# A change to a kernel

A Trainium2 kernel in raw Bass. Each change is traced through the code before it is run; then its result is given, and at the end why.

## The inputs

From the reference program:

~~~python
D_MODEL = 1024
BATCH = 1
SEQ = 512
DEPTH = 2
DEC_BATCH = 8
DEC_SEQ = 1
PAST_LEN = 4096
PAGE_SIZE = 128
DN_HEADS = 4
DN_DK = 128
DN_DV = 128
CONV_W = 4
DN_CHUNK = 64
ATT_HEADS = 8
KV_HEADS = 2
HEAD_DIM = 64
IDX_HEADS = 4
IDX_DIM = 64
TOPK_MAX = 256
ROPE_THETA = 500000.0
ROT_FRACTION = 4
Q_BLOCK = 128
MEM_LEN = 256
MEM_HEADS = 4
MEM_HEAD_DIM = 128
N_KEYS = 128
N_EXPERTS = N_KEYS * N_KEYS
PEER_HEADS = 8
PEER_QDIM = 256
PEER_TOPK = 16
PEER_BLOCK = 128
NORM_EPS = 1e-6
DN_QK_W = DN_HEADS * DN_DK
DN_V_W = DN_HEADS * DN_DV
CONV_DIM = 2 * DN_QK_W + DN_V_W
ATT_Q_W = ATT_HEADS * HEAD_DIM
ATT_KV_W = KV_HEADS * HEAD_DIM
IDX_Q_W = IDX_HEADS * IDX_DIM
MEM_W = MEM_HEADS * MEM_HEAD_DIM
IN_SPLITS = (CONV_DIM, DN_V_W, DN_HEADS, DN_HEADS, ATT_Q_W, ATT_KV_W, ATT_KV_W, IDX_Q_W, IDX_DIM, IDX_HEADS, D_MODEL, D_MODEL)
N_IN = CONV_DIM + DN_V_W + 2 * DN_HEADS + ATT_Q_W + 2 * ATT_KV_W + IDX_Q_W + IDX_DIM + IDX_HEADS + 2 * D_MODEL
F32 = jnp.float32
~~~

The reference program's inputs, by name, type and shape:

~~~text
x_prompt: float32 [1, 512, 1024]
x_sample: float32 [8, 1, 1024]
cache_k: float32 [320, 128, 2, 2, 64]
cache_v: float32 [320, 128, 2, 2, 64]
cache_kidx: float32 [320, 128, 2, 64]
state_conv: float32 [2, 8, 3, 1536]
state_delta: float32 [2, 8, 4, 128, 128]
cache_mem_k: float32 [2, 8, 256, 4, 128]
cache_mem_v: float32 [2, 8, 256, 4, 128]
page_table: int32 [8, 32]
mem_prompt: float32 [1, 256, 1024]
norm_mix: float32 [2, 1024]
w_in: float32 [2, 1024, 5196]
dn_conv_w: float32 [2, 4, 1536]
dn_a_log: float32 [2, 4]
dn_dt_bias: float32 [2, 4]
dn_norm: float32 [2, 128]
w_dn_up: float32 [2, 512, 1024]
w_att_up: float32 [2, 512, 1024]
w_o: float32 [2, 1024, 1024]
norm_mem_q: float32 [2, 1024]
norm_mem_kv: float32 [2, 1024]
w_mq: float32 [2, 1024, 512]
w_mk: float32 [2, 1024, 512]
w_mv: float32 [2, 1024, 512]
w_mo: float32 [2, 512, 1024]
norm_ffn: float32 [2, 1024]
peer_wq: float32 [2, 1024, 2048]
peer_keys: float32 [2, 8, 2, 128, 128]
peer_u: float32 [2, 16384, 1024]
peer_v: float32 [2, 16384, 1024]
norm_final: float32 [1024]
~~~

## The kernel

This version passes the check below. Parts that the changes do not touch are left out, as marked.

~~~python
from contextlib import contextmanager, ExitStack
import numpy as np
import concourse.bass as bass
from concourse import mybir
FP32 = mybir.dt.float32
FP32R = mybir.dt.float32r
I32 = mybir.dt.int32
U32 = mybir.dt.uint32
ALU = mybir.AluOpType
ACT = mybir.ActivationFunctionType
AX = mybir.AxisListType
ds = bass.ds
P = 128
D = 1024
KD = D // P
T = 512
# ... lines 17 to 20 left out
TOK = T + B
TOKP = NT * P
PAST, PAGE = 4096, 128
PAGES = PAST // PAGE
# ... lines 25 to 37 left out
NK = 128
# ... lines 39 to 56 left out
def host_constants():
# ... lines 58 to 60 left out
    cols["ident"] = (p == f)
# ... lines 62 to 103 left out
def in_order(eng, sem):
    count = [0]
    def step(ins):
        count[0] += 1
        ins.then_inc(sem, 1)
        eng.wait_ge(sem, count[0])
    return step
def norm_transposed(g, src, tiles, gains, dst):
    nc = g.nc
    with ExitStack() as ctx:
        gain = ctx.enter_context(g.buffer("gain", [P, 1, KD], FP32))
# ... lines 115 to 122 left out
        with nc.Fori(0, tiles) as i:
            with stage(g, "squared", "rooted", "vec", "turned") as (block, squared, rooted, vec, turned):
# ... lines 125 to 144 left out
                def _(pe):
                    pe.wait_ge(vec, 3)
                    for k in range(KD):
                        last = nc.tensor.transpose(g.ps[:, k // 4, (k % 4) * P:(k % 4 + 1) * P],
                                                   xn[:, k * P:(k + 1) * P], g.ident)
                    last.then_inc(turned, 1)
def linear(g, name, weights, nk, nw, chunks, groups, only=None):
# ... lines 152 to 160 left out
    with stage(g, name + "_w0", name + "_w1", "v_full", "a_full", "v_free", "a_free") as (
            block, w0, w1, v_full, a_full, v_free, a_free):
# ... lines 163 to 166 left out
        def _(sp):
            for u in range(2):
                sp.dma_start(wbuf(u), weights(u)).then_inc(w_in[u], 16)
            if chunks > 2:
                with sp.Fori(1, chunks // 2) as it:
                    for u in range(2):
# ... lines 173 to 175 left out
                        else:
                            sp.wait_ge(a_full, (it - 1) * n_a + len(through) - sum(through))
                        sp.dma_start(wbuf(u), weights(it * 2 + u)).then_inc(w_in[u], 16)
        @block.tensor
        def _(pe):
            with pe.Fori(0, chunks // 2) as it:
                at_v = at_a = 0
                for u in range(2):
                    pe.wait_ge(w_in[u], it * 16 + 16)
                    for n, (parts, _) in enumerate(groups(it * 2 + u, wbuf(u))):
# ... lines 186 to 188 left out
                        else:
                            slot, full, free, total, at = 2 + at_a % 2, a_full, a_free, n_a, at_a
                            at_a += 1
                        pe.wait_ge(free, it * total + (at + 1))
                        for side, (lhs, rhs, rows, width) in enumerate(parts):
# ... lines 194 to 197 left out
        def drain(eng, mine, full, free, total, first, kind):
            eng.sem_inc(free, 2)
            with eng.Fori(0, chunks // 2) as it:
                at = 0
                for u in range(2):
                    for n, (parts, evac) in enumerate(groups(it * 2 + u, wbuf(u))):
                        if to_vector[u * count + n] != mine:
                            continue
                        slot = first + at % 2
                        eng.wait_ge(full, it * total + (at + 1))
# ... lines 208 to 215 left out
        if n_a:
            @block.scalar
            def _(act):
                drain(act, False, a_full, a_free, n_a, 2, "scalar")
def copy(g, kind, dst, src):
    if kind == "vector":
        return g.nc.vector.tensor_copy(dst, src)
    return g.nc.scalar.copy(dst, src)
# ... lines 224 to 227 left out
def token_major(g, name, weights, lhs, nk, nw, chunks, evac, only=None, tiles=NT):
# ... lines 229 to 232 left out
def channel_major(g, name, weights, rhs, nk, nw, chunks, evac, only=None, side=True, width=T):
    def groups(j, w):
        out = []
        for m in range(nw // P):
            parts = [(lambda k, m=m: w[:, k, m * P:(m + 1) * P], lambda k: rhs[:, k, 0:width], P, width)]
            if side:
                parts.append((lambda k, m=m: w[:, k, m * P:(m + 1) * P], lambda k: rhs[:, k, T:TOK], P, B))
# ... lines 240 to 242 left out
def convolution(g, l, d, conv):
    nc = g.nc
    S0 = CW - 1 + T
    with ExitStack() as ctx:
# ... lines 247 to 249 left out
        sig = ctx.enter_context(g.buffer("sig", [P, CC, TOK], FP32))
        win = cin[:, :, S0:S0 + B * CW].rearrange("p c (b w) -> p c b w", w=CW)
        with stage(g, "past_in", "turned", "zeroed") as (block, past_in, turned, zeroed):
# ... lines 253 to 260 left out
            def _(pe):
                pe.wait_ge(past_in, 32)
                for c in range(CC):
                    last = nc.tensor.transpose(g.ps[:, 0, c * 24:(c + 1) * 24], past[:, c * P:(c + 1) * P],
                                               g.ident[0:24, 0:24])
# ... lines 266 to 273 left out
        def evac(kind, c, main, side):
            copy(g, kind, cin[:, ds(c, 1), CW - 1:S0].rearrange("p a n -> p (a n)"), main)
            return copy(g, kind, win[:, ds(c, 1), :, CW - 1].rearrange("p a b -> p (a b)"), side)
        channel_major(g, "conv", weight_rows(d["w_in"], l, 0, KD, 0, 384), g.ht, KD, 384, 4, evac)
        with stage(g, "stored", "vec", "squashed") as (block, stored, vec, squashed):
# ... lines 279 to 290 left out
            def _(dve):
                step = in_order(dve, vec)
                for c in range(CC):
                    def srcs(w):
                        return (cin[:, c, w:w + T], win[:, c, :, w])
                    for part, lo, hi in ((0, 0, T), (1, T, TOK)):
# ... lines 297 to 307 left out
def delta_features(g, l, d, conv, kn, vn, gb):
    nc = g.nc
    gg, beta = gb[:, :, 0:H], gb[:, :, H:2 * H]
    with ExitStack() as ctx:
        sq = ctx.enter_context(g.buffer("sq2", [P, 2, TOK], FP32))
        rt = ctx.enter_context(g.buffer("rt", [P, 2, TOK], FP32))
# ... lines 314 to 316 left out
        with stage(g, "squared", "summed", "epsed", "rooted", "vec") as (block, squared, summed, epsed, rooted, vec):
# ... lines 318 to 328 left out
            def _(pe):
                for c in range(2 * H):
# ... lines 331 to 334 left out
                    nc.tensor.matmul(g.ps[:, 2 + c % 2, 0:B], g.ones, sq[:, c % 2, T:TOK], start=True,
                                     stop=True).then_inc(summed, 1)
            @block.vector
            def _(dve):
                step = in_order(dve, vec)
                for c in range(2 * H):
                    dve.wait_ge(summed, c + 1)
                    nc.vector.tensor_scalar(rt[:, c % 2, 0:T], g.ps[:, c % 2, :], EPS, None, ALU.add)
                    nc.vector.tensor_scalar(rt[:, c % 2, T:TOK], g.ps[:, 2 + c % 2, 0:B], EPS, None,
# ... lines 344 to 349 left out
        with stage(g, "par_in", "vec", "act_done", "turned", "copied") as (block, par_in, vec, act_done, turned, copied):
# ... lines 351 to 355 left out
            def _(sp):
                for n, v in enumerate((d["dn_a_log"], d["dn_dt_bias"])):
# ... lines 358 to 388 left out
            def _(pe):
                for n in range(2 * TT):
                    if n >= 2:
                        pe.wait_ge(copied, n - 1)
                    for h in range(H):
                        last = nc.tensor.transpose(g.ps[:, n % 2, h * P:(h + 1) * P],
                                                   conv[:, (1 + n // TT) * H + h, (n % TT) * P:(n % TT + 1) * P], g.ident)
                    last.then_inc(turned, 1)
def delta_prompt(g, l, d, conv, kn, vn, gb, o_all):
    nc = g.nc
    W = H * P
    with ExitStack() as ctx:
# ... lines 401 to 404 left out
        S, gbc, d1, e1, e2, low, lowT, lev, M, MT, Pm, aq, r, vnew, vs, t1 = (
            sb(n) for n in ("S", "gbc", "d1", "e1", "e2", "low", "lowT", "lev", "M", "MT", "Pm", "aq", "r", "vnew", "vs", "t1"))
# ... lines 407 to 420 left out
        with nc.Fori(0, TT) as c:
# ... lines 422 to 426 left out
            with stage(g, "vec", "grams", "sums", "exps", "level_p", "level_m", "state_read", "solved",
# ... lines 428 to 431 left out
                def _(dve):
# ... lines 433 to 440 left out
                    step(nc.vector.tensor_copy(M[:], mask(g.ident)))
                    step(nc.vector.tensor_copy(MT[:], mask(g.ident)), "started")
                    dve.wait_ge(sums, 1)
                    step(nc.vector.tensor_copy(gc[:], g.ps[:, 1, 0:2 * H]))
                    step(nc.vector.tensor_tensor(dif[:], gc[:, H:2 * H], gc[:, 0:H], ALU.subtract), "gc")
                    step(nc.vector.tensor_tensor(d1[:], bank(0), over(gc[:, 0:H]), ALU.subtract))
# ... lines 447 to 458 left out
                    for s in range(7):
# ... lines 460 to 463 left out
                        step(nc.vector.tensor_tensor(M[:], M[:], bank(6), ALU.subtract))
                        step(nc.vector.tensor_tensor(MT[:], MT[:], bank(7), ALU.subtract), f"M{s}")
# ... lines 466 to 468 left out
                    step(nc.vector.tensor_tensor(r[:], r[:], t1[:], ALU.subtract), "rhs")
# ... lines 470 to 479 left out
                def _(act):
                    nc.scalar.copy(qk[:], conv[:, 0:2 * H, ds(c * P, P)])
                    nc.scalar.copy(kc[:], kn[:, ds(c, 1), :, :].rearrange("p a h n -> p (a h) n")).then_inc(fetched, 1)
# ... lines 483 to 489 left out
                def _(pe):
# ... lines 491 to 502 left out
                    for h in range(H):
                        last = nc.tensor.transpose(bank(4)[:, h, :], low[:, h, :], g.ident)
# ... lines 505 to 524 left out
def delta_sample(g, l, d, conv, gb, o_all):
    nc = g.nc
    N = B * H
    with ExitStack() as ctx:
        def sb(name, *shape):
            return ctx.enter_context(g.buffer(name, shape, FP32))
        S = sb("states", P, N, DK)
# ... lines 532 to 544 left out
        def cols(first):
            return conv[:, first:first + H, T:TOK].rearrange("p h b -> p b h")
        with stage(g, "states_in", "ab_out", "ab_in", "exped", "stored") as (
# ... lines 548 to 561 left out
            def _(act):
                act.wait_ge(ab_in, 16)
                nc.scalar.activation(eg[:], ab[:, :, 0:H], ACT.Exp)
                nc.scalar.copy(bb[:], ab[:, :, H:2 * H])
# ... lines 566 to 571 left out
        with stage(g, "vec", "multiplied", "turned", "outer", "o_turned", "stored") as (
# ... lines 573 to 577 left out
            def _(dve):
# ... lines 579 to 582 left out
                step(nc.vector.tensor_tensor(t1[:], vv[:], t1[:], ALU.subtract))
# ... lines 584 to 590 left out
                step(nc.vector.tensor_tensor(ud[:], rows[:, 1:2, :].to_broadcast([N, N, DK]),
                                             g.ident[0:N, 0:N].unsqueeze(2).to_broadcast([N, N, DK]), ALU.mult))
# ... lines 593 to 599 left out
            def _(pe):
# ... lines 601 to 605 left out
                nc.tensor.transpose(g.ps[0:N, 2, 0:P], kq[:, :, 0], g.ident)
                nc.tensor.transpose(g.ps[0:N, 2, P:2 * P], u[:], g.ident).then_inc(turned, 1)
                for h in range(H):
                    last = nc.tensor.transpose(g.ps[0:B, 3, h * P:(h + 1) * P], o[:, h, :], g.ident)
# ... lines 610 to 620 left out
def turn_tokens(g, src, dst, tiles):
    nc = g.nc
    with stage(g, "turned", "copied") as (block, turned, copied):
        @block.tensor
        def _(pe):
            for t in range(tiles):
                if t >= 2:
                    pe.wait_ge(copied, t - 1)
                for k in range(4):
                    last = nc.tensor.transpose(g.ps[:, t % 2, k * P:(k + 1) * P], src(t, k), g.ident)
                last.then_inc(turned, 1)
        @block.scalar
        def _(act):
            for t in range(tiles):
                act.wait_ge(turned, t + 1)
                nc.scalar.copy(dst[:, :, t * P:(t + 1) * P],
# ... lines 637 to 672 left out
def rotary(g, l, d):
    nc = g.nc
    with ExitStack() as ctx:
        tmp = ctx.enter_context(g.buffer("rot", [P, 4, NT, AH + KV, HALF], FP32))
        with stage(g, "vec", "stored") as (block, vec, stored):
            @block.vector
            def _(dve):
                step = in_order(dve, vec)
                for first, heads in ((N_Q, AH + KV), (N_QI, IH + 1)):
                    v = g.nat[:, :, first:first + heads * HD].rearrange("p t (h e) -> p t h e", e=HD)
# ... lines 683 to 685 left out
                    for t in range(NT):
                        for n, (x, y) in enumerate(((x1, cos), (x2, sin), (x2, cos), (x1, sin))):
                            step(nc.vector.tensor_tensor(tmp[:, n, t, 0:heads, :], x[:, t], y[:, t], ALU.mult))
                        step(nc.vector.tensor_tensor(x1[:, t], tmp[:, 0, t, 0:heads, :], tmp[:, 1, t, 0:heads, :], ALU.subtract))
# ... lines 690 to 704 left out
def sparse_prompt(g, l, d, oat):
    nc = g.nc
    with ExitStack() as ctx:
# ... lines 708 to 712 left out
        with stage(g, "turned", "copied") as (block, turned, copied):
            @block.tensor
            def _(pe):
                for n, c0 in enumerate((N_K, N_K + HD, N_KI)):
                    for t in range(TT):
                        last = nc.tensor.transpose(g.ps[0:HD, n, t * P:(t + 1) * P], g.nat[:, t, c0:c0 + HD], g.ident)
                    last.then_inc(turned, 1)
            @block.vector
            def _(dve):
                for n, dst in enumerate((kT[:, 0, :], kT[:, 1, :], kiT[:])):
                    dve.wait_ge(turned, n + 1)
                    nc.vector.tensor_copy(dst, g.ps[0:HD, n, :])
        with ExitStack() as inner:
# ... lines 726 to 742 left out
            with nc.Fori(0, TT) as qt:
                with stage(g, "fetched", "turned", "back", "scored", "relued", "vec", "multiplied", "shifted", "exped",
# ... lines 745 to 748 left out
                    def _(act):
                        def cols(c0, w):
                            return g.nat[:, ds(qt, 1), c0:c0 + w].rearrange("p a n -> p (a n)")
                        nc.scalar.copy(qc[:], cols(N_Q, AH * HD))
                        nc.scalar.copy(qic[:], cols(N_QI, IH * ID))
                        nc.scalar.mul(wic[:], cols(N_WI, IH), IH ** -0.5).then_inc(fetched, 1)
                        act.wait_ge(turned, 1)
                        for b in range(2):
                            nc.scalar.copy(qT[:, 4 * b:4 * b + 4, :].rearrange("p h n -> p (h n)"), g.ps[0:HD, b, :])
                        nc.scalar.copy(qiT[:].rearrange("p h n -> p (h n)"), g.ps[0:ID, 2, :]).then_inc(back, 1)
# ... lines 759 to 761 left out
                        for h in range(AH):
# ... lines 763 to 766 left out
                            nc.scalar.copy(pT[:, h % 2, :, :].rearrange("p k n -> p (k n)"),
                                           g.ps[:, 4 + h % 2, :]).then_inc(p_back, 1)
                    @block.tensor
                    def _(pe):
                        pe.wait_ge(fetched, 1)
                        for h in range(AH):
                            nc.tensor.transpose(g.ps[0:HD, h // 4, (h % 4) * P:(h % 4 + 1) * P],
                                                qc[:, h * HD:(h + 1) * HD], g.ident)
                        for h in range(IH):
                            last = nc.tensor.transpose(g.ps[0:ID, 2, h * P:(h + 1) * P], qic[:, h * ID:(h + 1) * ID], g.ident)
# ... lines 777 to 786 left out
                        for h in range(AH):
# ... lines 788 to 790 left out
                            for k in range(TT):
                                last = nc.tensor.transpose(g.ps[:, 4 + h % 2, k * P:(k + 1) * P],
                                                           pr[:, h % 2, k * P:(k + 1) * P], g.ident)
# ... lines 794 to 855 left out
def sparse_sample(g, l, d, oat):
    nc = g.nc
    GRP = 4
    NG = PAGES // GRP
    HALVES = TOPK_S // P
    KEYS = PAST + 8
    with ExitStack() as ctx:
# ... lines 863 to 873 left out
        with ExitStack() as inner:
# ... lines 875 to 884 left out
            with stage(g, "vec", "turned", "w_out", "w_in", "cleared") as (block, vec, turned, w_out, w_in, cleared):
# ... lines 886 to 915 left out
                def _(pe):
                    pe.wait_ge(vec, 9)
                    for x in range(4):
                        nc.tensor.transpose(g.ps[:, 0, x * B:(x + 1) * B], q4[:, x, :], g.ident[0:B, 0:B])
                    for h in range(IH):
                        last = nc.tensor.transpose(g.ps[:, 1, h * B:(h + 1) * B],
                                                   qi2[:, h].rearrange("b a e -> b (a e)"), g.ident[0:B, 0:B])
                    last.then_inc(turned, 1)
            with stage(g, "ki_in0", "ki_in1", "turned", "back", "dotted", "relued", "weighed", "kept") as (
                    block, ki_in0, ki_in1, turned, back, dotted, relued, weighed, kept):
                ki_in = (ki_in0, ki_in1)
                def load(eng, c, u, q):
                    for b in range(q * (B // 2), (q + 1) * (B // 2)):
                        for pg in range(GRP):
                            page = eng.value_load(g.pages[0:1, ds(c * GRP + (b * PAGES + pg), 1)],
                                                  min_val=0, max_val=d["cache_kidx"].shape[0] - 1)
                            eng.dma_start(ki[:, u, b * GRP + pg, :],
# ... lines 933 to 935 left out
                def _(sp):
# ... lines 937 to 939 left out
                    with sp.Fori(1, NG // 2) as it:
# ... lines 941 to 945 left out
                def _(pe):
                    with pe.Fori(0, NG // 2) as it:
                        for u in range(2):
# ... lines 949 to 956 left out
                            for b in range(B):
                                for a in range(GRP // 2):
                                    pair = ki[:, u, b * GRP + 2 * a:b * GRP + 2 * a + 2, :]
                                    last = nc.tensor.transpose(g.ps[:, b % 2, a * P:(a + 1) * P],
                                                               pair.rearrange("p n e -> p (n e)"), g.ident)
# ... lines 962 to 969 left out
                def _(act):
                    with act.Fori(0, NG // 2) as it:
                        for n in range(2 * B):
                            act.wait_ge(turned, it * (2 * B) + (n + 1))
                            nc.scalar.copy(kiT[:, n % 2].rearrange("p a s -> p (a s)"),
                                           g.ps[:, n % 2, 0:GRP * P // 2]).then_inc(back, 1)
                @block.vector
                def _(dve):
                    with dve.Fori(0, NG // 2) as it:
# ... lines 979 to 989 left out
        with ExitStack() as inner:
# ... lines 991 to 997 left out
            with stage(g, "vec") as (block, vec):
                @block.vector
                def _(dve):
# ... lines 1001 to 1013 left out
                    with dve.Fori(0, TOPK_S // 8) as r:
# ... lines 1015 to 1026 left out
            with stage(g, "table_in", "turned", "vec") as (block, table_in, turned, vec):
# ... lines 1028 to 1032 left out
                def _(pe):
                    for x in range(HALVES):
                        last = nc.tensor.transpose(g.ps[:, 0, x * B:(x + 1) * B], pos[:, x * P:(x + 1) * P], g.ident[0:B, 0:B])
# ... lines 1036 to 1057 left out
        with ExitStack() as inner:
# ... lines 1059 to 1069 left out
            with stage(g, "new_in", "vec") as (block, new_in, vec):
# ... lines 1071 to 1084 left out
                def _(dve):
# ... lines 1086 to 1089 left out
                    for a, buf in enumerate((ks, vs)):
# ... lines 1091 to 1096 left out
            with stage(g, "turned", "back", "multiplied") as (block, turned, back, multiplied):
                @block.tensor
                def _(pe):
# ... lines 1100 to 1106 left out
                    for n in range(B // 2):
                        for i in range(2 * HALVES):
                            last = nc.tensor.transpose(g.ps[:, n % 2, i * P:(i + 1) * P],
                                                       ks[:, 2 * n + i // HALVES, i % HALVES, :], g.ident)
# ... lines 1111 to 1115 left out
                def _(act):
                    for n in range(B // 2):
                        act.wait_ge(turned, n + 1)
                        nc.scalar.copy(ksT[:, n % 2, :], g.ps[:, n % 2, :]).then_inc(back, 1)
# ... lines 1120 to 1122 left out
            with stage(g, "turned", "back", "out_ready") as (block, turned, back, out_ready):
                @block.tensor
                def _(pe):
                    for x in range(HALVES):
                        last = nc.tensor.transpose(g.ps[:, 0, x * B * AH:(x + 1) * B * AH], sc[:, x * P:(x + 1) * P],
                                                   g.ident[0:B * AH, 0:B * AH])
# ... lines 1129 to 1140 left out
                def _(dve):
# ... lines 1142 to 1144 left out
                    for half in range(2):
                        nc.vector.tensor_copy(
                            oat[half * HD:(half + 1) * HD, :, T:TOK],
                            g.ps[half * HD:(half + 1) * HD, 1, 0:B * AH].rearrange("p (b k a) -> p a k b", k=4, a=2)[:, half])
def merge(g, l, d, ot, oat):
    nc = g.nc
    with ExitStack() as ctx:
        gate = ctx.enter_context(g.buffer("gate", [P, 2 * KD, TOK], FP32))
        def squash(kind, m, main, side):
            nc.scalar.activation(gate[:, ds(m, 1), 0:T].rearrange("p a n -> p (a n)"), main, ACT.Sigmoid)
            return nc.scalar.activation(gate[:, ds(m, 1), T:TOK].rearrange("p a n -> p (a n)"), side, ACT.Sigmoid)
        channel_major(g, "gates", weight_rows(d["w_in"], l, 0, KD, C_G, 512), g.ht, KD, 512, 4, squash, only="scalar")
        for w, src, first in ((d["w_dn_up"], ot, 0), (d["w_att_up"], oat, KD)):
            def scale(kind, m, main, side):
                v = gate[:, ds(m + first, 1), :].rearrange("p a n -> p (a n)")
                nc.vector.tensor_tensor(v[:, 0:T], v[:, 0:T], main, ALU.mult)
                return nc.vector.tensor_tensor(v[:, T:TOK], v[:, T:TOK], side, ALU.mult)
            channel_major(g, "up", weight_rows(w, l, 0, H, 0, 512), src, H, 512, 2, scale, only="vector")
        with stage(g, "added") as (block, added):
            @block.vector
            def _(dve):
                nc.vector.memset(g.ht[:, :, TOK:TOKP], 0.0)
                nc.vector.tensor_tensor(g.ht[:, :, 0:TOK], gate[:, 0:KD, :], gate[:, KD:2 * KD, :], ALU.add)
    token_major(g, "w_o", weight_rows(d["w_o"], l, 0, KD, 0, 512), g.ht, KD, 512, 2,
                lambda kind, t, j, ps: add_to_x(g, t, j, ps), only="vector")
def add_to_x(g, t, j, ps, w=512):
    x = g.x[:, t, ds(j * w, w)]
    return g.nc.vector.tensor_tensor(x, x, ps, ALU.add)
def memory(g, l, d):
    nc = g.nc
    N = B * MH
    with ExitStack() as ctx:
# ... lines 1177 to 1180 left out
        with ExitStack() as inner:
            mem = inner.enter_context(g.buffer("mem", [P, MT_, D], FP32))
            mt = inner.enter_context(g.buffer("memT", [P, KD, MEM], FP32))
# ... lines 1184 to 1189 left out
            for w, dst in ((d["w_mk"], mk), (d["w_mv"], mv)):
                token_major(g, "mkv", weight_rows(w, l, 0, KD, 0, 256), mt, KD, 256, 2,
                            lambda kind, t, j, ps: copy(g, kind, dst[:, t, ds(j * 256, 256)], ps), tiles=MT_)
# ... lines 1193 to 1199 left out
        norm_transposed(g, g.x, NT, d["norm_mem_q"].rearrange("l (k p) -> p l k", p=P)[:, ds(l, 1), :], g.ht)
        qT = sb("mqT", P, MH, TOK)
# ... lines 1202 to 1204 left out
        def evac(kind, m, main, side):
            copy(g, kind, qT[:, ds(m, 1), 0:T].rearrange("p a n -> p (a n)"), main)
            return copy(g, kind, qT[:, ds(m, 1), T:TOK].rearrange("p a n -> p (a n)"), side)
        channel_major(g, "mq", weight_rows(d["w_mq"], l, 0, KD, 0, 256), g.ht, KD, 256, 2, evac)
        with stage(g, "turned", "copied") as (block, turned, copied):
            @block.tensor
            def _(pe):
                for h in range(MH):
                    for t in range(MT_):
                        last = nc.tensor.transpose(g.ps[:, h, t * P:(t + 1) * P], mk[:, t, h * MD:(h + 1) * MD], g.ident)
                last.then_inc(turned, 1)
            @block.scalar
            def _(act):
                act.wait_ge(turned, 1)
                nc.scalar.copy(mkT[:], g.ps[:, 0:MH, 0:MEM])
        with ExitStack() as inner:
# ... lines 1221 to 1226 left out
            with stage(g, "multiplied", "maxed", "exped", "turned", "back", "ready", "rows_out", "inverted",
# ... lines 1228 to 1231 left out
                def _(pe):
# ... lines 1233 to 1238 left out
                    for i in range(NI):
# ... lines 1240 to 1244 left out
                        for k in range(MT_):
                            last = nc.tensor.transpose(g.ps[:, 2 + i % 2, k * P:(k + 1) * P], pr[:, i % 2, k * P:(k + 1) * P], g.ident)
# ... lines 1247 to 1272 left out
                def _(act):
                    for i in range(NI):
# ... lines 1275 to 1282 left out
                        nc.scalar.copy(pT[:, i % 2, :, :].rearrange("p k n -> p (k n)"), g.ps[:, 2 + i % 2, 0:MEM]).then_inc(back, 1)
# ... lines 1284 to 1287 left out
def memory_sample(g, l, d, qT, omT):
    nc = g.nc
    N = B * MH
    with ExitStack() as ctx:
# ... lines 1292 to 1301 left out
        with stage(g, "vec") as (block, vec):
            @block.vector
            def _(dve):
                step = in_order(dve, vec)
                step(nc.vector.memset(qz[:], 0.0))
                step(nc.vector.tensor_copy(
                    qz[:].rearrange("p (b h x) -> p b h x", b=B, h=MH)[:, :, :, 0],
                    qT[:, :, T:TOK].rearrange("p h b -> p b h")))
                nc.vector.memset(omT[:, :, TOK:TOKP], 0.0)
        with stage(g, "k_in0", "k_in1", "turned", "back", "multiplied") as (block, k_in0, k_in1, turned, back, multiplied):
# ... lines 1312 to 1320 left out
            def _(pe):
# ... lines 1322 to 1328 left out
                for b in range(B):
                    pe.wait_ge(k_in[b % 2], 16 * (b // 2 + 1))
                    for t in range(MT_):
                        for h in range(MH):
                            last = nc.tensor.transpose(g.ps[:, 2 * (b % 2) + t, h * P:(h + 1) * P],
                                                       kin[:, b % 2, t, h * MD:(h + 1) * MD], g.ident)
# ... lines 1335 to 1339 left out
            def _(act):
                for b in range(B):
                    for t in range(MT_):
                        act.wait_ge(turned, b * MT_ + t + 1)
                        nc.scalar.copy(kT[:, b % 2, :, t * P:(t + 1) * P],
# ... lines 1345 to 1348 left out
        with stage(g, "k_in0", "k_in1", "turned", "back", "ready") as (block, k_in0, k_in1, turned, back, ready):
# ... lines 1350 to 1358 left out
            def _(pe):
                for t in range(MT_):
                    last = nc.tensor.transpose(g.ps[:, 0, t * N:(t + 1) * N], sc[:, t * P:(t + 1) * P], g.ident[0:N, 0:N])
# ... lines 1362 to 1372 left out
            def _(dve):
# ... lines 1374 to 1376 left out
                nc.vector.tensor_copy(omT[:, :, T:TOK], g.ps[:, 1, 0:N].rearrange("p (b h) -> p h b", b=B))
def peer_route(g, l, d, rT):
# ... lines 1379 to 1381 left out
    with ExitStack() as ctx:
# ... lines 1383 to 1386 left out
        def evac(kind, m, main, side):
            copy(g, kind, qT[:, ds(m, 1), 0:T].rearrange("p a n -> p (a n)"), main)
            return copy(g, kind, qT[:, ds(m, 1), T:TOK].rearrange("p a n -> p (a n)"), side)
        channel_major(g, "pq", weight_rows(d["peer_wq"], l, 0, KD, 0, 512), g.ht, KD, 512, 4, evac)
        q = sb("pq", P, HC, P)
        s = sb("ps", P, HC, NK)
# ... lines 1393 to 1401 left out
        with stage(g, "keys_in", "turned", "back") as (block, keys_in, turned, back):
# ... lines 1403 to 1408 left out
            def _(pe):
                pe.wait_ge(keys_in, 16 * HC // 8)
                for x in range(HC):
                    last = nc.tensor.transpose(g.ps[:, x // 4, (x % 4) * P:(x % 4 + 1) * P], s[:, x, :], g.ident)
# ... lines 1413 to 1415 left out
            def _(act):
                for b in range(HC // 4):
                    act.wait_ge(turned, b + 1)
                    nc.scalar.copy(keysT[:, 4 * b:4 * b + 4, :].rearrange("p x k -> p (x k)"), g.ps[:, b, :])
            @block.vector
            def _(dve):
                nc.vector.memset(qT[:, :, TOK:TOKP], 0.0)
        with nc.Fori(0, NT) as t:
            with stage(g, "fetched", "scored", "back", "vec", "exped", "turned") as (
# ... lines 1425 to 1427 left out
                def _(dve):
# ... lines 1429 to 1455 left out
                    step(nc.vector.tensor_tensor(best[:], best[:], small[:, 0, :].unsqueeze(2).to_broadcast([P, PH, PTOP]),
                                                 ALU.subtract), "shifted")
# ... lines 1458 to 1477 left out
                def _(act):
                    nc.scalar.copy(q[:], qT[:, :, ds(t * P, P)]).then_inc(fetched, 1)
                    for b in range(HC // 4):
                        act.wait_ge(scored, b + 1)
                        nc.scalar.copy(s[:, 4 * b:4 * b + 4, :].rearrange("p x k -> p (x k)"), g.ps[:, b, :]).then_inc(back, 1)
# ... lines 1483 to 1485 left out
                    nc.scalar.copy(rT[:, :, ds(t * P, P)], g.ps[:, 4, 0:3 * P].rearrange("p (a n) -> p a n", a=3))
                @block.tensor
                def _(pe):
# ... lines 1489 to 1495 left out
                    for a in range(3):
                        last = nc.tensor.transpose(g.ps[:, 4, a * P:(a + 1) * P], route[:, a, :], g.ident)
                    last.then_inc(turned, 1)
GB = 104
NB = TOK // GB
QUADS = GB // 4
def peer_gates(g, rT):
    nc = g.nc
    with ExitStack() as ctx:
        out = ctx.enter_context(g.buffer("gates", [P, 2, NK, GB], FP32))
        hot = ctx.enter_context(g.buffer("hot2", [P, 2, 4, 2, NK], FP32))
        with stage(g, "hot_ready", "multiplied", "emptied", "stored0", "stored1") as (
# ... lines 1508 to 1510 left out
            def _(dve):
                dve.sem_inc(multiplied, 2)
                for blk in range(NB):
                    with dve.Fori(0, QUADS // 2) as it:
# ... lines 1515 to 1523 left out
            def _(pe):
                pe.sem_inc(emptied, 2)
                for blk in range(NB):
                    with pe.Fori(0, QUADS // 2) as it:
                        for u in range(2):
                            pe.wait_ge(hot_ready, it * 2 + (blk * QUADS + u + 1))
                            pe.wait_ge(emptied, it * 2 + (blk * QUADS + u + 1))
                            for x in range(4):
                                last = nc.tensor.matmul(g.ps[:, u, x * P:(x + 1) * P], hot[:, u, x, 1, :], hot[:, u, x, 0, :],
                                                        start=True, stop=True)
                            last.then_inc(multiplied, 1)
            @block.scalar
            def _(act):
                for blk in range(NB):
                    if blk >= 2:
                        act.wait_ge(stored[blk % 2], 16 * (blk // 2))
                    with act.Fori(0, QUADS // 2) as it:
                        for u in range(2):
                            act.wait_ge(multiplied, it * 2 + (blk * QUADS + u + 3))
                            nc.scalar.copy(out[:, blk % 2, :, ds(it * 8 + 4 * u, 4)],
                                           g.ps[:, u, :].rearrange("p (x k) -> p k x", x=4)).then_inc(emptied, 1)
            @block.sync
            def _(sp):
                for blk in range(NB):
                    sp.wait_ge(emptied, (blk + 1) * QUADS + 2)
                    sp.dma_start(g.gates[:, :, blk * GB:(blk + 1) * GB], out[:, blk % 2]).then_inc(stored[blk % 2], 16)
                sp.wait_ge(stored0, 16 * ((NB + 1) // 2))
                sp.wait_ge(stored1, 16 * (NB // 2))
def peer_experts(g, l, d):
    nc = g.nc
    GT = 2
    NG = NK // GT
    HALF_TOK = TOK // 2
    COMBOS = [(t, n) for t in range(NT) for n in range(2)]
    PART = [COMBOS[0:5], COMBOS[5:10]]
    NCB = len(COMBOS)
    uview = d["peer_u"].rearrange("l (i p) n -> p (l i) n", p=P)
    vview = d["peer_v"].rearrange("l (i p) n -> p (l i) n", p=P)
    with ExitStack() as ctx:
        def sb(name, *shape, dt=FP32):
            return ctx.enter_context(g.buffer(name, shape, dt))
        flat = g.wb[:].rearrange("p a k n -> p (a k n)")
        raw = flat.rearrange("p (w a i n) -> p w a i n", w=2, a=2, i=GT)
        ub, vb = raw[:, 0], raw[:, 1]
        ht = [sb(f"ht{x}", P, KD, TOK, dt=FP32R) for x in "hl"]
        v2 = [sb(f"v{x}", P, 2, GT, D, dt=FP32R) for x in "hl"]
        u2 = [sb(f"u{x}", P, KD, P, dt=FP32R) for x in "hl"]
        z2 = [sb(f"z{x}", P, 2, GT, TOKP, dt=FP32R) for x in "hl"]
        gt = sb("gt", P, 2, GT, TOK)
        act_out = sb("act_out", P, 2, TOK)
        TERMS = ((0, 0), (0, 1), (1, 0))
        def value(x):
            return x.bitcast(FP32)
        with stage(g, "high", "vec") as (block, high, vec):
            @block.scalar
            def _(act):
                for k in range(KD):
                    nc.scalar.copy(ht[0][:, k, :], g.ht[:, k, 0:TOK]).then_inc(high, 1)
            @block.vector
            def _(dve):
                for k in range(KD):
                    dve.wait_ge(high, k + 1)
                    nc.vector.tensor_tensor(ht[1][:, k, :], g.ht[:, k, 0:TOK], value(ht[0][:, k, :]), ALU.subtract)
                for x in range(2):
                    nc.vector.memset(value(z2[x][:, :, :, TOK:TOKP]), 0.0)
        with stage(g, "u_in0", "u_in1", "v_in0", "v_in1", "g_in0", "g_in1", "turned", "a_full", "out_full",
                   "u_high", "v_high", "gelued", "z_high", "u_low", "v_low", "gated", "z_low", "out_free") as (
                       block, u_in0, u_in1, v_in0, v_in1, g_in0, g_in1, turned, a_full, out_full,
# ... lines 1592 to 1606 stand in the diff
                        if before is not None:
                            sp.wait_ge(gated, before)
                        sp.dma_start(gt[:, u], g.gates[:, ds(G * GT, GT), :]).then_inc(g_in[u], 16)
                        if before is not None:
                            sp.wait_ge(v_low, before)
                        sp.dma_start(vb[:, u], vview[:, ds(l * NK + G * GT, GT), :]).then_inc(v_in[u], 16)
                pairs(sp, emit)
            def combo_bank(w, c):
                return 4 + (w * NCB + c) % 4
            @block.tensor
            def _(pe):
                pe.sem_inc(out_free, 4)
                def outputs(it, w, part):
                    for t, n in part:
                        c = COMBOS.index((t, n))
                        pe.wait_ge(out_free, it * (2 * NCB) + (w * NCB + c + 1))
                        for m, (i, (x, y)) in enumerate((i, xy) for i in range(GT) for xy in TERMS):
                            last = nc.tensor.matmul(g.ps[:, combo_bank(w, c), :], z2[x][:, w, i, t * P:(t + 1) * P],
# ... lines 1625 to 1658 stand in the diff
                outputs(NG // 2 - 1, 1, COMBOS)
# ... lines 1660 to 1680 stand in the diff
                def outputs(it, w, part):
                    for t, n in part:
                        c = COMBOS.index((t, n))
                        rows = P if t < TT else B
# ... lines 1685 to 1713 stand in the diff
    norm_transposed(g, g.x, NT, d["norm_ffn"].rearrange("l (k p) -> p l k", p=P)[:, ds(l, 1), :], g.ht)
    with ExitStack() as ctx:
        rT = ctx.enter_context(g.buffer("routeT", [P, 3, TOKP], FP32))
        peer_route(g, l, d, rT)
        peer_gates(g, rT)
    peer_experts(g, l, d)
def layer(g, l, d):
    nc = g.nc
    mixer(g, l, d)
    memory(g, l, d)
    peer(g, l, d)
    with stage(g, "counted") as (block, counted):
        @block.vector
        def _(dve):
            nc.vector.tensor_scalar(g.layer[:], g.layer[:], 1.0, None, ALU.add)
def final(g, d):
    nc = g.nc
    with ExitStack() as ctx:
        gain = ctx.enter_context(g.buffer("fgain", [P, D], FP32))
        y = ctx.enter_context(g.buffer("y", [P, NT, D], FP32))
        ss = ctx.enter_context(g.buffer("fss", [P, 4, NT], FP32))
        with stage(g, "gain_in", "squared", "vec", "rooted", "stored") as (block, gain_in, squared, vec, rooted, stored):
            @block.sync
            def _(sp):
                sp.dma_start(gain[:], d["norm_final"].rearrange("(a n) -> a n", a=1).to_broadcast([P, D])).then_inc(gain_in, 16)
                sp.wait_ge(vec, 2 + 2 * NT)
                sp.dma_start(d["y_prompt"][0].rearrange("(t p) n -> p t n", p=P), y[:, 0:TT, :]).then_inc(stored, 16)
                sp.dma_start(d["y_sample"][:, 0, :], y[0:B, TT, :]).then_inc(stored, 16)
                sp.wait_ge(stored, 32)
            @block.scalar
            def _(act):
                for t in range(NT):
                    nc.scalar.activation(y[:, t, :], g.x[:, t, :], ACT.Square, accum_out=ss[:, 0, t:t + 1]).then_inc(squared, 1)
                act.wait_ge(vec, 1)
                nc.scalar.activation(ss[:, 2, :], ss[:, 1, :], ACT.Sqrt).then_inc(rooted, 1)
            @block.vector
            def _(dve):
                step = in_order(dve, vec)
                dve.wait_ge(squared, NT)
                step(nc.vector.tensor_scalar(ss[:, 1, :], ss[:, 0, :], 1.0 / D, EPS, ALU.mult, ALU.add))
                dve.wait_ge(rooted, 1)
                step(nc.vector.reciprocal(ss[:, 3, :], ss[:, 2, :]))
                dve.wait_ge(gain_in, 16)
                for t in range(NT):
                    step(nc.vector.tensor_scalar(y[:, t, :], g.x[:, t, :], ss[:, 3, t:t + 1], None, ALU.mult))
                    step(nc.vector.tensor_tensor(y[:, t, :], y[:, t, :], gain[:], ALU.mult))
def mixer(g, l, d):
    nc = g.nc
    norm_transposed(g, g.x, NT, d["norm_mix"].rearrange("l (k p) -> p l k", p=P)[:, ds(l, 1), :], g.ht)
    with ExitStack() as ctx:
        def sb(name, shape, dt=FP32):
            return ctx.enter_context(g.buffer(name, shape, dt))
        g.nat = sb("nat", [P, NT, NAT_W])
        o_all = sb("o_all", [P, NT, H, DK])
        wn = NAT_W // 4
        token_major(g, "nat", weight_rows(d["w_in"], l, 0, KD, C_Z, wn), g.ht, KD, wn, 4,
                    lambda kind, t, j, ps: copy(g, kind, g.nat[:, t, ds(j * wn, wn)], ps))
        with ExitStack() as inner:
            def sbi(name, shape, dt=FP32):
                return inner.enter_context(g.buffer(name, shape, dt))
            conv = sbi("conv", [P, CC, TOK])
            convolution(g, l, d, conv)
            kn = sbi("kn", [P, TT, H, DK])
            vn = sbi("vn", [P, TT, H, DK])
            gb = sbi("gb", [P, NT, 2 * H])
            delta_features(g, l, d, conv, kn, vn, gb)
            delta_prompt(g, l, d, conv, kn, vn, gb, o_all)
            delta_sample(g, l, d, conv, gb, o_all)
# ... lines 1782 to 1788 left out
def program(nc, d, where):
    with ExitStack() as ctx:
# ... lines 1791 to 1798 left out
        g.ident, g.ones, g.triu, g.strict = const("ident"), const("ones"), const("triu"), const("strict")
# ... lines 1800 to 1807 left out
        g.ht = sb("ht", [P, KD, TOKP])
        g.wb = sb("wb", [P, 2, KD, 512])
# ... lines 1810 to 1812 left out
        g.gates = nc.dram_tensor("gates", [P, NK, TOK], FP32, kind="Internal").ap()
        g.gathered = ctx.enter_context(nc.semaphore("gathered"))
        g.ps = ctx.enter_context(nc.psum_tensor("ps", [P, 8, 512], FP32))
# ... lines 1816 to 1828 left out
        with nc.Fori(0, DEPTH) as l:
# ... lines 1830 to 1855 left out
~~~

## The check

Each version is built for the chip and then run in the instruction-level simulator with its race detector on. The run must end, and the outputs must be finite and agree with the reference within bounds. A version can fail by a data race, a semaphore race, a deadlock, NaN or inf, wrong values, a read of memory that it has not written, or a refusal by the build. The simulator fills memory that was never written with NaN and refuses most reads of bytes that still belong to an earlier tile.

## Change 1, to the kernel above

~~~diff
--- before.py
+++ after.py
@@ -1592,15 +1592,16 @@
                        u_high, v_high, gelued, z_high, u_low, v_low, gated, z_low, out_free):
             u_in, v_in, g_in = (u_in0, u_in1), (v_in0, v_in1), (g_in0, g_in1)
             def pairs(eng, emit):
-                emit(0)
-                with eng.Fori(1, NG // 2) as it:
-                    emit(it)
+                emit(0, "first")
+                with eng.Fori(1, NG // 2 - 1) as it:
+                    emit(it, "")
+                emit(NG // 2 - 1, "last")
             @block.sync
             def _(sp):
-                def emit(it):
+                def emit(it, place):
                     for u in range(2):
                         G = it * 2 + u
-                        before = None if isinstance(it, int) else (it - 1) * (2 * GT) + (u + 1) * GT
+                        before = None if place == "first" else (it - 1) * (2 * GT) + (u + 1) * GT
                         if before is not None:
                             sp.wait_ge(turned, before)
                         sp.dma_start(ub[:, u], uview[:, ds(l * NK + G * GT, GT), :]).then_inc(u_in[u], 16)
@@ -1625,34 +1626,38 @@
                                                     v2[y][:, w, i, n * 512:(n + 1) * 512],
                                                     start=(m == 0), stop=(m == 3 * GT - 1))
                         last.then_inc(out_full, 1)
-                def emit(it):
-                    first = isinstance(it, int)
-                    for u in range(2):
-                        for i in range(GT):
-                            very_first = first and u == 0 and i == 0
-                            done = it * (2 * GT) + (u * GT + i)
+                def turn(it, n):
+                    u, i = n // GT, n % GT
+                    if i == 0:
+                        pe.wait_ge(u_in[u], it * 16 + 16)
+                    for k in range(KD):
+                        last = nc.tensor.transpose(g.ps[:, k // 4, (k % 4) * P:(k % 4 + 1) * P],
+                                                   ub[:, u, i, k * P:(k + 1) * P], g.ident)
+                    last.then_inc(turned, 1)
+                def emit(it, place):
+                    if place == "first":
+                        turn(it, 0)
+                    for n in range(2 * GT):
+                        u, i = n // GT, n % GT
+                        done = it * (2 * GT) + n
+                        if not (place == "first" and n == 0):
+                            pe.wait_ge(gelued, done)
+                        pe.wait_ge(u_low, done + 1)
+                        for hf in range(2):
+                            for m, (k, (x, y)) in enumerate((k, xy) for k in range(KD) for xy in TERMS):
+                                last = nc.tensor.matmul(g.ps[:, 2 + hf, 0:HALF_TOK], u2[x][:, k, :],
+                                                        ht[y][:, k, hf * HALF_TOK:(hf + 1) * HALF_TOK],
+                                                        start=(m == 0), stop=(m == 3 * KD - 1))
+                        last.then_inc(a_full, 1)
+                        if n + 1 < 2 * GT:
+                            turn(it, n + 1)
+                        elif place != "last":
+                            turn(it + 1, 0)
+                        if not (place == "first" and u == 0):
                             if i == 0:
-                                pe.wait_ge(u_in[u], it * 16 + 16)
-                            if not very_first:
-                                pe.wait_ge(u_low, done)
-                            for k in range(KD):
-                                last = nc.tensor.transpose(g.ps[:, k // 4, (k % 4) * P:(k % 4 + 1) * P],
-                                                           ub[:, u, i, k * P:(k + 1) * P], g.ident)
-                            last.then_inc(turned, 1)
-                            if not (first and u == 0):
-                                if i == 0:
-                                    pe.wait_ge(z_low, it * (2 * GT) + (u * GT + 2))
-                                    pe.wait_ge(v_low, it * (2 * GT) + u * GT)
-                                outputs(it if u == 1 else it - 1, 1 - u, PART[i])
-                            if not very_first:
-                                pe.wait_ge(gelued, done)
-                            pe.wait_ge(u_low, done + 1)
-                            for hf in range(2):
-                                for m, (k, (x, y)) in enumerate((k, xy) for k in range(KD) for xy in TERMS):
-                                    last = nc.tensor.matmul(g.ps[:, 2 + hf, 0:HALF_TOK], u2[x][:, k, :],
-                                                            ht[y][:, k, hf * HALF_TOK:(hf + 1) * HALF_TOK],
-                                                            start=(m == 0), stop=(m == 3 * KD - 1))
-                            last.then_inc(a_full, 1)
+                                pe.wait_ge(z_low, it * (2 * GT) + (u * GT + 2))
+                                pe.wait_ge(v_low, it * (2 * GT) + u * GT)
+                            outputs(it if u == 1 else it - 1, 1 - u, PART[i])
                 pairs(pe, emit)
                 pe.wait_ge(z_low, NG * GT + 2)
                 pe.wait_ge(v_low, NG * GT)
@@ -1660,21 +1665,29 @@
             turned_tile = g.ps[:, 0:2, :].rearrange("p a n -> p (a n)")
             @block.scalar
             def _(act):
-                with act.Fori(0, NG // 2) as it:
+                def split(it, n):
+                    u, i = n // GT, n % GT
+                    act.wait_ge(turned, it * (2 * GT) + (n + 1))
+                    nc.scalar.copy(u2[0][:].rearrange("p k e -> p (k e)"), turned_tile).then_inc(u_high, 1)
+                    if i == 0:
+                        act.wait_ge(v_in[u], it * 16 + 16)
+                    nc.scalar.copy(v2[0][:, u, i, :], vb[:, u, i, :]).then_inc(v_high, 1)
+                def emit(it, place):
+                    if place == "first":
+                        split(it, 0)
                     for n in range(2 * GT):
-                        u, i = n // GT, n % GT
                         this = it * (2 * GT) + (n + 1)
-                        act.wait_ge(turned, this)
-                        nc.scalar.copy(u2[0][:].rearrange("p k e -> p (k e)"), turned_tile).then_inc(u_high, 1)
-                        if i == 0:
-                            act.wait_ge(v_in[u], it * 16 + 16)
-                        nc.scalar.copy(v2[0][:, u, i, :], vb[:, u, i, :]).then_inc(v_high, 1)
                         act.wait_ge(a_full, this)
                         act.wait_ge(z_low, this)
                         nc.scalar.activation(act_out[:, n % 2, :].rearrange("p (a t) -> p a t", a=2),
                                              g.ps[:, 2:4, 0:HALF_TOK], ACT.Gelu).then_inc(gelued, 1)
                         act.wait_ge(gated, this)
-                        nc.scalar.copy(z2[0][:, u, i, 0:TOK], act_out[:, n % 2, :]).then_inc(z_high, 1)
+                        nc.scalar.copy(z2[0][:, n // GT, n % GT, 0:TOK], act_out[:, n % 2, :]).then_inc(z_high, 1)
+                        if n + 1 < 2 * GT:
+                            split(it, n + 1)
+                        elif place != "last":
+                            split(it + 1, 0)
+                pairs(act, emit)
             @block.vector
             def _(dve):
                 dve.sem_inc(z_low, 2)
@@ -1685,29 +1698,36 @@
                         dve.wait_ge(out_full, it * (2 * NCB) + (w * NCB + c + 1))
                         x = g.x[0:rows, t, n * 512:(n + 1) * 512]
                         nc.vector.tensor_tensor(x, x, g.ps[0:rows, combo_bank(w, c), :], ALU.add).then_inc(out_free, 1)
-                def emit(it):
-                    first = isinstance(it, int)
-                    for u in range(2):
-                        for i in range(GT):
-                            n = u * GT + i
-                            this = it * (2 * GT) + (n + 1)
-                            dve.wait_ge(u_high, this)
-                            nc.vector.tensor_tensor(u2[1][:].rearrange("p k e -> p (k e)"), turned_tile,
-                                                    value(u2[0][:].rearrange("p k e -> p (k e)")),
-                                                    ALU.subtract).then_inc(u_low, 1)
-                            dve.wait_ge(v_high, this)
-                            nc.vector.tensor_tensor(v2[1][:, u, i, :], vb[:, u, i, :], value(v2[0][:, u, i, :]),
-                                                    ALU.subtract).then_inc(v_low, 1)
-                            if not (first and u == 0):
-                                outputs(it if u == 1 else it - 1, 1 - u, PART[i])
-                            if i == 0:
-                                dve.wait_ge(g_in[u], it * 16 + 16)
-                            dve.wait_ge(gelued, this)
-                            a = act_out[:, n % 2, :]
-                            nc.vector.tensor_tensor(a, a, gt[:, u, i, :], ALU.mult).then_inc(gated, 1)
-                            dve.wait_ge(z_high, this)
-                            nc.vector.tensor_tensor(z2[1][:, u, i, 0:TOK], a, value(z2[0][:, u, i, 0:TOK]),
-                                                    ALU.subtract).then_inc(z_low, 1)
+                def split(it, n):
+                    u, i = n // GT, n % GT
+                    this = it * (2 * GT) + (n + 1)
+                    dve.wait_ge(u_high, this)
+                    nc.vector.tensor_tensor(u2[1][:].rearrange("p k e -> p (k e)"), turned_tile,
+                                            value(u2[0][:].rearrange("p k e -> p (k e)")),
+                                            ALU.subtract).then_inc(u_low, 1)
+                    dve.wait_ge(v_high, this)
+                    nc.vector.tensor_tensor(v2[1][:, u, i, :], vb[:, u, i, :], value(v2[0][:, u, i, :]),
+                                            ALU.subtract).then_inc(v_low, 1)
+                def emit(it, place):
+                    if place == "first":
+                        split(it, 0)
+                    for n in range(2 * GT):
+                        u, i = n // GT, n % GT
+                        this = it * (2 * GT) + (n + 1)
+                        if i == 0:
+                            dve.wait_ge(g_in[u], it * 16 + 16)
+                        dve.wait_ge(gelued, this)
+                        a = act_out[:, n % 2, :]
+                        nc.vector.tensor_tensor(a, a, gt[:, u, i, :], ALU.mult).then_inc(gated, 1)
+                        dve.wait_ge(z_high, this)
+                        nc.vector.tensor_tensor(z2[1][:, u, i, 0:TOK], a, value(z2[0][:, u, i, 0:TOK]),
+                                                ALU.subtract).then_inc(z_low, 1)
+                        if n + 1 < 2 * GT:
+                            split(it, n + 1)
+                        elif place != "last":
+                            split(it + 1, 0)
+                        if not (place == "first" and u == 0):
+                            outputs(it if u == 1 else it - 1, 1 - u, PART[i])
                 pairs(dve, emit)
                 outputs(NG // 2 - 1, 1, COMBOS)
 def peer(g, l, d):
~~~

### Trace

1. The diff, hunk by hunk.
   - `pairs`: `emit(0, "first")`, a loop over trips 1 to 30 (NG = 64, so NG // 2 = 32), then `emit(31, "last")`.
   - Sync: only the test for `before` changes.
   - PE: `turn` (transposes into banks 0 and 1, `turned`) is issued one tile early, after the A matmuls into banks 2 and 3 and before `outputs`. `outputs` reads `z2` and `v2` and writes banks 4 to 7. The wait `u_low, done` goes.
   - ACT: `split` (writes `u2[0]` and `v2[0]`) moves to the tail of the preceding tile. The loop goes through `pairs`.
   - DVE: `split` (writes `u2[1]` and `v2[1]`) moves to the tail of the preceding tile, ahead of `outputs`.

2. Loop bounds and counts. `turn(0,0)` in "first" makes `turned` 1. Tiles n = 0, 1, 2 turn the next tile and n = 3 turns tile 0 of the next trip, so every later trip adds 4. "last" skips its final turn, giving 128 in all. ACT waits `it * 4 + n + 1`, which for `split(it + 1, 0)` is `it * 4 + 5`, the right count. `it + 1` and `it * 2 + u` are legal for both an int and a loop value. The counts agree.

3. Banks 0 and 1: can `turn(it, n + 1)` overwrite a tile that ACT or DVE still reads? PE runs `pe.wait_ge(u_low, done + 1)` before the A matmuls of tile n, and the turn comes after them. That `u_low` is raised by DVE's read of `turned_tile`, itself behind `u_high`, which is raised by ACT's read. Both reads are finished, so the removed wait is replaced by a stronger one.

4. Banks 2 and 3: tile n waits `gelued, done`, meaning that the Gelu of tile n - 1 has read them. For tile 0 of trip 1 that is `gelued` 4. Closed.

5. `u2`: does `split(it, n + 1)` overwrite weights that the A matmuls of tile n still read? ACT has waited `a_full, this`, raised by the last A matmul, and the Trainium skill's page on TensorE states that matmuls complete in program order. DVE writes `u2[1]` only after the matching `u_high`, behind the same wait. Closed.

6. `ub` and a possible deadlock. `turn(1, 0)` waits `u_in[0]` at 32. Sync issues that load after `turned` 2, and its earlier trip-0 loads wait for nothing. In a middle trip, Sync has first to pass the u = 1 loads of trip it, which wait `turned`, `gated` and `v_low` at `(it - 1) * 4 + 4`. All three are reached before PE's tile 3 of trip it, since PE's own `gelued` waits follow them. No cycle here.

7. `z2`: outputs with w = 1 - u read both i of `z2[x][:, w]`. The next write to that half is ACT's copy at tile (w, 0), after `act.wait_ge(a_full, this)` for that tile. PE issues that tile's A matmuls after the second part of the outputs, so `a_full` covers those reads. Closed.

8. `v2`: is the half that `outputs` reads still held when `split` writes it? In the unchanged lines, `outputs` reads `v2[y][:, w, i, ...]` with i over both values of `range(GT)`, for every combo of either part. Take trip 0.
   - PE at n = 2 (u = 1, i = 0): A matmuls, `turn(0, 3)`, then `outputs(0, 0, PART[0])`, combos 0 to 4 with w = 0.
   - PE at n = 3: A matmuls, `a_full` becomes 4, then `turn(1, 0)` takes `turned` to 5, then `outputs(0, 0, PART[1])`, combos 5 to 9, which read `v2[x][:, 0, 0, :]` and `v2[x][:, 0, 1, :]`.
   - ACT at n = 3: waits `a_full` 4, Gelu, `gated` 4, the `z2` copy, then `split(1, 0)`: `act.wait_ge(turned, 5)`, the `u2[0]` copy, `act.wait_ge(v_in[0], 32)`, then a write of `v2[0][:, 0, 0, :]`.

   Before the change the turn of tile (1, 0) stood after PART[1] on PE, so `turned` 5 implied that those reads were done. Now `turned` 5 comes before them.

9. Could another wait on ACT's path close it? `a_full` 4 precedes the outputs. `z_low, this` = 4, with the initial 2, is met by tile 1. `gated` 4 comes from DVE after `gelued` 4. DVE has by then passed `outputs(0, 0, PART[0])`, which waits `out_full` only up to 5, from combos 0 to 4. `v_in[0]` 32 needs Sync to pass `gated` 2 and `v_low` 2, both early. Nothing waits for `out_full` 6 to 10, so ACT's write of `v2[0][:, 0, 0, :]` is unordered with the reads by combos 5 to 8.

10. Combos 5 to 9 against DVE. DVE's tail at n = 3 is `split(1, 0)`, which writes `v2[1][:, 0, 0, :]`, and only then `outputs(0, 0, PART[1])`. PE's combo 9 waits `out_free` at 10. With the initial 4 it needs six drains, combos 0 to 5, and combo 5 is drained after `split(1, 0)`. So combo 9 always reads the new tile's `v2` for i = 0, a certain wrong operand. Combos 5 to 8 need only drains of combos 1 to 4, already made at n = 2, so they run free beside both writers. PE's `v_low` wait at i = 0 is a lower bound and holds nobody back. No deadlock follows: combo 5 does not depend on the blocked drain.

11. A middle trip repeats it on both halves: at n = 1 `split(it, 2)` writes `v2[:, 1, 0]` while PART[1] with w = 1 is read, and n = 3 does the same to half 0. In "last", n = 3 makes no split, but n = 1 still does. Of the remaining reuse, `act_out[:, n % 2]` is guarded by `z_low, this`, and `vb` by `v_low`.

12. Weighing. Every change of half has unordered writes by ACT and DVE to `v2` against PE reads. The TensorE work of five combos, six matmuls each, is long enough to overlap, and the lack of ordering does not depend on timing. Wrong values from combo 9 are equally certain, but they show only in the outputs, after the race detector has met the unordered pair in the first trip. The forecast is a data race on `v2`.

Verdict before the run: it fails with a data race (chance of passing: 3 in 100).

### Result

The version failed with a data race.

~~~text
RaceCondition: Single-core race (core 0)
WRITE(vh_386) without proper synchronization with prior op READ(vh_386) which is PE instruction #3915, but this WRITE is only synchronized with PE instructions through #3894.
Prior Instruction I-12293 :  PE Matmult out=[dt.float32@ps_set+2048:[[4096, 128], [1, 512]]] in=[dt.float32r@vh_386_set:[[4096, 128], [1, 512]], dt.float32r@zl_391_set+512:[[2560, 128], [1, 128]]] start_tensor_calc=False stop_tensor_calc=False tile_size=(128, 128) tile_position=(0, 0) 
Current Instruction I-13235 : ACT TensorCopy wait:S[v_in0_398]>=32 out=[dt.float32r@vh_386_set:[[4096, 128], [1, 1024]]] in=[dt.float32@wb_6_set+4096:[[8192, 128], [1, 1024]]]  update:S[v_high_406]++1
~~~

## Trying a fix

Step 8. `vh_386` is `v2[0]`, `zl_391` is `z2[1]`; offset 512 (t = 4) and bank 4 make PE's read combo 8. The write, behind `v_in0` 32, is ACT's `split(1, 0)`. `v2` needs a wait past `outputs`; `a_full` of the split's own tile supplies it.

~~~diff
--- before.py
+++ after.py
@@ -1670,7 +1670,4 @@
                     act.wait_ge(turned, it * (2 * GT) + (n + 1))
                     nc.scalar.copy(u2[0][:].rearrange("p k e -> p (k e)"), turned_tile).then_inc(u_high, 1)
-                    if i == 0:
-                        act.wait_ge(v_in[u], it * 16 + 16)
-                    nc.scalar.copy(v2[0][:, u, i, :], vb[:, u, i, :]).then_inc(v_high, 1)
                 def emit(it, place):
                     if place == "first":
@@ -1682,4 +1679,8 @@
                         nc.scalar.activation(act_out[:, n % 2, :].rearrange("p (a t) -> p a t", a=2),
                                              g.ps[:, 2:4, 0:HALF_TOK], ACT.Gelu).then_inc(gelued, 1)
+                        u, i = n // GT, n % GT
+                        if i == 0:
+                            act.wait_ge(v_in[u], it * 16 + 16)
+                        nc.scalar.copy(v2[0][:, u, i, :], vb[:, u, i, :]).then_inc(v_high, 1)
                         act.wait_ge(gated, this)
                         nc.scalar.copy(z2[0][:, n // GT, n % GT, 0:TOK], act_out[:, n % 2, :]).then_inc(z_high, 1)
@@ -1706,7 +1707,4 @@
                                             value(u2[0][:].rearrange("p k e -> p (k e)")),
                                             ALU.subtract).then_inc(u_low, 1)
-                    dve.wait_ge(v_high, this)
-                    nc.vector.tensor_tensor(v2[1][:, u, i, :], vb[:, u, i, :], value(v2[0][:, u, i, :]),
-                                            ALU.subtract).then_inc(v_low, 1)
                 def emit(it, place):
                     if place == "first":
@@ -1720,4 +1718,7 @@
                         a = act_out[:, n % 2, :]
                         nc.vector.tensor_tensor(a, a, gt[:, u, i, :], ALU.mult).then_inc(gated, 1)
+                        dve.wait_ge(v_high, this)
+                        nc.vector.tensor_tensor(v2[1][:, u, i, :], vb[:, u, i, :], value(v2[0][:, u, i, :]),
+                                                ALU.subtract).then_inc(v_low, 1)
                         dve.wait_ge(z_high, this)
                         nc.vector.tensor_tensor(z2[1][:, u, i, 0:TOK], a, value(z2[0][:, u, i, 0:TOK]),
~~~

Both `v2` writes of tile n now follow `a_full` of tile n, which PE raises after the previous tile's `outputs`; DVE inherits this through `v_high`. The early turns and `u2` splits stay. `v_low` still reaches 128, and each half is split before PE waits for it. The new risk is a cycle among `v_in`, `v_low` and `gated`; Sync needs only the preceding trip's counts, so none is seen. A second hidden race remains possible but unlikely. Chance of passing: 90 in 100.

The patched version passed the check.

The run confirms that the check passes with both `v2` writes moved (not run on a chip). This cures the fault and keeps the early turns and `u2` splits. It gives up splitting `v2` one tile ahead, also for i = 1, where change 1 did not race. On both engines the `v2` write now also stands later than in the kernel before change 1, where it came ahead of the same tile's Gelu step. The two `v2` writes could also stand after the `split` calls at the tail of tile n, on ACT and on DVE, ahead of DVE's `outputs`. No hunk was tested alone.

## Why change 1 failed

The rule, from the message: a write must be synchronised with every earlier read of its bytes by another engine. Before the change, the next half's first turn stood after PART[1] on PE, so ACT's wait on `turned` covered those reads, and DVE followed through `v_high`.

A chip would be harmed: the Trainium skill's overview calls unsynced concurrent access a real hazard.

The trace in hindsight. The forecast was right. Steps 8 and 9 decided it: `turned` 5 comes before PART[1], and no other wait on ACT's path covers those reads.

Step 12 is false in "Every change of half has unordered writes": at n = 1 of the first trip, `if not (place == "first" and u == 0)` skips `outputs`, so `split(0, 2)` meets no reads of half 1.

Step 12's "long enough to overlap" is a guess about timing; the verdict did not need it.

Step 3 is false in "a stronger one": for the turn of tile n + 1 the removed wait and `u_low, done + 1` ask for the same count, and the kept wait already stood before the A matmuls. Its conclusion about banks 0 and 1 holds.

Step 10's second fault, combo 9 on new weights, follows from the code, but the message does not show it. The patched version lacks it: before draining PART[1] at n = 3, DVE writes half 1 of `v2` while PE reads half 0.

To carry over. When an instruction that raises a semaphore is issued earlier, list every buffer whose reuse relied on that semaphore coming after other accesses, and find another wait for each. Here `turned` guarded the transposed tile and also, through its place after `outputs`, the `v2` half.
